# A change to a kernel

A Trainium2 kernel in Tile. Each change is traced through the code before it is run; then its result is given, and at the end why.

## The inputs

From the reference program:

~~~python
D_MODEL = 1024
BATCH = 1
SEQ = 128
DEPTH = 1
DEC_BATCH = 1
DEC_SEQ = 1024
PAST_LEN = 128
GRID_W = 64
HEAD_DIM = 64
ATTN_WIDTH = D_MODEL // 2
N_Q_HEADS = ATTN_WIDTH // HEAD_DIM
N_KV_HEADS = N_Q_HEADS // 4
KV_GROUP = N_Q_HEADS // N_KV_HEADS
AXIS_DIM = HEAD_DIM // 2
ROPE_THETA = 10000.0
ATTN_SCALE = HEAD_DIM ** -0.5
Q_BLOCK = 128
MLSTM_WIDTH = D_MODEL - ATTN_WIDTH
MLSTM_HEADS = 4
MLSTM_DK = MLSTM_WIDTH // MLSTM_HEADS
MLSTM_DV = MLSTM_DK
CHUNK = 128
D_FF = -(-8 * D_MODEL // (3 * 256)) * 256
EPS = 1e-6
F32 = jnp.float32
SPLIT_WIDTHS = [N_Q_HEADS * HEAD_DIM, N_KV_HEADS * HEAD_DIM, N_KV_HEADS * HEAD_DIM,
                MLSTM_WIDTH, MLSTM_WIDTH, MLSTM_WIDTH, MLSTM_WIDTH, 4 * MLSTM_HEADS]
N_IN = sum(SPLIT_WIDTHS)
SPLIT_POINTS = [int(v) for v in np.cumsum(SPLIT_WIDTHS)[:-1]]
kernel_name = 'hybrid_gqa_mlstm_diffusion_step'
_drawn_inputs = setup_inputs
def setup_inputs(seed: int = 0) -> dict:
    key = jax.random.key(seed)
    ks = jax.random.split(key, 24)
    nrm = lambda k, shape, s=1.0: jax.random.normal(k, shape, F32) * s
    base_gate = jnp.array([0.0, 1.0, 0.0, 1.0], F32)[:, None] * jnp.linspace(3.0, 6.0, MLSTM_HEADS, dtype=F32)[None, :]
    return {
        'x_prompt': nrm(ks[0], (BATCH, SEQ, D_MODEL)),
        'x_sample': nrm(ks[1], (DEC_BATCH, DEC_SEQ, D_MODEL)),
        'cache_k': nrm(ks[2], (DEC_BATCH, DEPTH, PAST_LEN, N_KV_HEADS, HEAD_DIM)),
        'cache_v': nrm(ks[3], (DEC_BATCH, DEPTH, PAST_LEN, N_KV_HEADS, HEAD_DIM)),
        'state_C': nrm(ks[4], (DEC_BATCH, DEPTH, 2, MLSTM_HEADS, MLSTM_DK, MLSTM_DV), 0.1),
        'state_n': nrm(ks[5], (DEC_BATCH, DEPTH, 2, MLSTM_HEADS, MLSTM_DK), 0.1),
        'state_m': nrm(ks[6], (DEC_BATCH, DEPTH, 2, MLSTM_HEADS), 0.5),
        'c': nrm(ks[7], (DEC_BATCH, D_MODEL)),
        'c_ctx': nrm(ks[8], (D_MODEL,)),
        'w_ada': nrm(ks[9], (DEPTH, D_MODEL, 6 * D_MODEL), 0.5 * D_MODEL ** -0.5),
        'b_ada': nrm(ks[10], (DEPTH, 6 * D_MODEL), 0.02),
        'norm1_w': 1.0 + nrm(ks[11], (DEPTH, D_MODEL), 0.05),
        'w_in': nrm(ks[12], (DEPTH, D_MODEL, N_IN), D_MODEL ** -0.5),
        'gate_bias': base_gate + nrm(ks[13], (DEPTH, 4, MLSTM_HEADS), 0.1),
        'q_norm_w': 1.0 + nrm(ks[14], (DEPTH, HEAD_DIM), 0.05),
        'k_norm_w': 1.0 + nrm(ks[15], (DEPTH, HEAD_DIM), 0.05),
        'mlstm_norm_w': 1.0 + nrm(ks[16], (DEPTH, MLSTM_WIDTH), 0.05),
        'w_out': nrm(ks[17], (DEPTH, D_MODEL, D_MODEL), D_MODEL ** -0.5),
        'norm2_w': 1.0 + nrm(ks[18], (DEPTH, D_MODEL), 0.05),
        'w_gu': nrm(ks[19], (DEPTH, D_MODEL, 2 * D_FF), D_MODEL ** -0.5),
        'w_down': nrm(ks[20], (DEPTH, D_FF, D_MODEL), D_FF ** -0.5),
        'final_norm_w': 1.0 + nrm(ks[21], (D_MODEL,), 0.05),
    }
def setup_inputs(seed=0):
    import zlib
    import numpy as np
    out = dict(_drawn_inputs(seed))
    spreads = {}
    factors = {'cache_k': 8.0,
     'cache_v': 8.0,
     'state_C': 8.0,
     'state_n': 8.0,
     'state_m': 8.0,
     'q_norm_w': 8.0,
     'mlstm_norm_w': 8.0,
     'norm2_w': 3.832}
    for name, (base, spread) in spreads.items():
        noise = np.random.default_rng([zlib.crc32(name.encode()), seed]).standard_normal(out[name].shape)
        drawn = base * np.exp(spread * noise) if base else spread * noise
        out[name] = __import__('jax').numpy.asarray(drawn.astype(out[name].dtype))
    for name, factor in factors.items():
        out[name] = (out[name] * factor).astype(out[name].dtype)
    return out
~~~

## The kernel

This version passes the check below. Parts that the changes do not touch are left out, as marked.

~~~python
import math
from contextlib import ExitStack
import concourse.bass as bass
import concourse.tile as tile
from concourse import mybir
from concourse._compat import with_exitstack
F32 = mybir.dt.float32
F32R = mybir.dt.float32r
F16 = mybir.dt.float16
BF16 = mybir.dt.bfloat16
I32 = mybir.dt.int32
AF = mybir.ActivationFunctionType
ALU = mybir.AluOpType
AX = mybir.AxisListType
PSUM = bass.MemoryType.PSUM
DRAM = bass.MemoryType.DRAM
P = 128
D = 1024
KD = D // P
NB = 9
NBL = 8
TOK = NB * P
NQ = 8
NKV = 2
HD = 64
NH = 4
N_IN = 2832
D_FF = 2816
NF = D_FF // P
EPS = 1e-6
# ... lines 31 to 43 stand in the diff
    mm = nc.tensor.matmul
    act = nc.scalar.activation
    dve = nc.vector
    pool = nc.gpsimd
    dma = nc.sync.dma_start
    uid = [0]
    def hot(n):
        return tc.high_priority(n)
    def nm(s):
        uid[0] += 1
        return f"{s}_{uid[0]}"
    def weave(main, side, n_main, n_side):
        due = 0.0
        for units in main:
            due += n_side / n_main * (units or 1)
            while due >= 1.0:
                next(side, None)
                due -= 1.0
    def emit(gen):
        for _ in gen:
            pass
    def chain(*gens):
        for g in gens:
            for v in g:
                yield v
# ... lines 69 to 79 left out
    w_gu = I["w_gu"][0]
    w_down = I["w_down"][0]
    cp = ctx.enter_context(tc.tile_pool(name="cp", bufs=1, reuse_waits="tile"))
    wp = ctx.enter_context(tc.tile_pool(name="wp", bufs=1, reuse_waits="tile"))
    drp = ctx.enter_context(tc.tile_pool(name="drp", bufs=1, space=DRAM, reuse_waits="tile"))
    es_b = ExitStack()
# ... lines 86 to 91 stand in the diff
    x1_d = [drp.tile([P, D], F32, name=f"x1_d{i}") for i in range(2 * CB)]
    wd_d = [drp.tile([P, 2, 2, 2, 512], F16, name=f"wd_d{j}") for j in range(NF // 2)]
    ident = cp.tile([P, P], F32, name="ident")
    dma(ident, I["k_ident"])
    def transpose(out, in_, n=P):
        nc.tensor.transpose(out, in_, ident[:n, :n])
    def bc(ap, axis, shape):
        return ap.unsqueeze(axis).to_broadcast(shape)
    def rsqrt(tp, ss, n, inv, cap=16, plus=EPS):
# ... lines 101 to 104 left out
        dve.tensor_scalar(out=v, in0=ss, scalar1=inv, scalar2=plus, op0=ALU.mult, op1=ALU.add)
        dve.tensor_scalar(out=h, in0=v.bitcast(I32), scalar1=1, scalar2=None, op0=ALU.logical_shift_right)
        dve.tensor_scalar(out=y.bitcast(I32), in0=h, scalar1=-1, scalar2=0x5F3759DF, op0=ALU.mult, op1=ALU.add)
        for _ in range(3):
            dve.tensor_tensor(out=t, in0=y, in1=y, op=ALU.mult)
            dve.scalar_tensor_tensor(out=t, in0=t, scalar=-0.5, in1=v, op0=ALU.mult, op1=ALU.mult)
            dve.scalar_tensor_tensor(out=y, in0=t, scalar=1.5, in1=y, op0=ALU.add, op1=ALU.mult)
        return y
    def sub(out, full, hi, eng):
        (dve if eng == "dve" else pool).tensor_tensor(out=out, in0=full, in1=hi, op=ALU.subtract)
# ... lines 115 to 120 left out
        raw = raw or wp.tile([P, 1024], F32, name=nm("raw"), tag="raw", bufs=2)
        hi = own[0] if own else wp.tile([P, 1024], F32R, name=nm("whi"), tag="whi", bufs=5)
# ... lines 123 to 137 left out
        ps = bank()
# ... lines 139 to 143 left out
        ps = bank()
# ... lines 145 to 193 left out
    vsc = cp.tile([P, 4], F32, name="vsc")
# ... lines 195 to 200 left out
    es_a = ExitStack()
    pA = es_a.enter_context(tc.tile_pool(name="pA", bufs=4, space=PSUM, reuse_waits="tile"))
    def bankA():
        return pA.tile([P, 512], F32, name=nm("wi"), tag="wi")
    es1 = ExitStack()
    gp = es1.enter_context(tc.tile_pool(name="gp", bufs=1, reuse_waits="tile"))
# ... lines 207 to 217 left out
    p0 = es0.enter_context(tc.tile_pool(name="p0", bufs=1, reuse_waits="tile"))
    es_w = ExitStack()
    awp = es_w.enter_context(tc.tile_pool(name="awp", bufs=1, side="right", reuse_waits="tile"))
# ... lines 221 to 236 left out
    ps = bank()
# ... lines 238 to 240 left out
    ps = bank()
# ... lines 242 to 246 left out
    act(thc, cT, AF.Tanh, scale=0.5)
# ... lines 248 to 269 left out
    def strip_products(ps, k, silp, rows, turn=0):
# ... lines 271 to 273 left out
        ps = new()
# ... lines 275 to 306 left out
    hp = ctx.enter_context(tc.tile_pool(name="hp", bufs=1, side="right", reuse_waits="tile"))
# ... lines 308 to 316 left out
    kvp = es_h.enter_context(tc.tile_pool(name="kvp", bufs=1, side="right", reuse_waits="tile"))
# ... lines 318 to 344 left out
    for c in range(NCH):
        if c > 0:
            normalise(c * CB, CB)
        for i in range(CB):
# ... lines 349 to 352 left out
            for half, ps in enumerate(xT[b] if b < 1 else transposed(b)):
                full = p0.tile([P, 4, P], F32, name=nm("full"), tag="full", bufs=3)
                for j in range(4):
                    k = half * 4 + j
                    if k in (1, 4, 7):
                        act(full[:, j, :], ps[:, j * P : (j + 1) * P], AF.Identity,
                            scale=scale1[:, k, cnd : cnd + 1], bias=shift1[:, k, cnd : cnd + 1])
# ... lines 360 to 375 left out
    def ada_rest(adp):
# ... lines 377 to 384 left out
        for u, (n, j, q, half) in enumerate(units):
# ... lines 386 to 404 left out
            pr = bank()
# ... lines 406 to 411 left out
    def linear_tok(pieces, c0, n, evac, groups=PAIRS, new=bankA):
        for grp in groups:
            banks = [new() for _ in grp]
            for k in range(KD):
                wh, wl = pieces[k // 2]
                for ps, b in zip(banks, grp):
                    c, i = divmod(b, CB)
                    sl = slice(i * P, (i + 1) * P)
                    ah, al = hTh[c][:, k, sl], hTl[c][:, k, sl]
                    mm(ps[:, :n], ah, wh[:, k % 2, c0 : c0 + n], start=(k == 0), stop=False)
                    mm(ps[:, :n], ah, wl[:, k % 2, c0 : c0 + n], start=False, stop=False)
                    mm(ps[:, :n], al, wh[:, k % 2, c0 : c0 + n], start=False, stop=(k == KD - 1))
                yield
            for ps, b in zip(banks, grp):
                evac(b, ps)
# ... lines 427 to 438 left out
        for _ in range(3):
# ... lines 440 to 446 left out
    def gate_work(mlp):
        def g1(name, dt=F32, rows=P):
            return mlp.tile([P, P + 1], dt, name=name, tag="cs", bufs=18)[0:rows, 0:P]
        one = g1("one")
# ... lines 451 to 462 left out
        ps = bank()
# ... lines 464 to 471 left out
        act(ga, ga, AF.Exp, scale=-1.0)
        dve.tensor_scalar(out=gb_, in0=ga, scalar1=1.0, scalar2=None, op0=ALU.add)
        act(gc, gb_, AF.Ln)
        act(gd, gc, AF.Exp, scale=-1.0)
# ... lines 476 to 491 left out
        for _ in range(10):
            yield
        ps = bank()
        transpose(ps[0:1, 0:P], ends[:, 0:1])
        transpose(ps[0:1, P : 2 * P], ends[:, 1:2])
        be, ae = g1("be", rows=1), g1("ae", rows=1)
# ... lines 498 to 527 left out
        for _ in range(8):
            yield
        ps = bank()
# ... lines 531 to 542 left out
        act(qw_, ai, AF.Exp, bias=nMe)
        act(qi_, NM, AF.Exp, bias=mcol[:, 0:1])
        dve.tensor_tensor(out=qe_, in0=NM, in1=bs, op=ALU.subtract)
        act(qe_, qe_, AF.Exp)
        parts = [g1(f"nmp{i}", BF16) for i in range(3)]
        dve.tensor_copy(parts[0], NM)
        dve.tensor_tensor(out=NM, in0=NM, in1=parts[0], op=ALU.subtract)
        dve.tensor_copy(parts[1], NM)
        dve.tensor_tensor(out=parts[2], in0=NM, in1=parts[1], op=ALU.subtract)
        for i in range(3):
            for d in range(2):
                dma(NM3[36 * i : 36 * i + 36, d, :], parts[i][64 * d : 64 * d + 36, :])
        for _ in range(6):
            yield
        ps = bank()
        for i, t in enumerate((ai, qw_, qi_, qe_)):
# ... lines 559 to 571 stand in the diff
        if skip:
            pool.tensor_tensor(out=xf[:, 0 : skip * nh], in0=xf[:, 0 : skip * nh], in1=bc(w, 1, [P, skip * nh, HD]), op=ALU.mult)
        if rb[1] == rb[0]:
            return
        t2 = qp.tile([P, 1024], F32, name=nm("nr1"), tag="nr0", bufs=1)[:, 0 : n * HD].rearrange("p (b h d) -> p b h d", b=nb, d=HD)
        for i, b in enumerate(range(rb[0], rb[1])):
            s4 = ss[:, b, :].rearrange("p (a f) -> p a f", a=2)
# ... lines 579 to 592 stand in the diff
        for b in (0, 4):
            norm_rope(qp, cc, ss, kall[:, b : b + 4], 4, NKV, kw, (b, b + 4))
            yield
        dma(O["new_cache_k"][0, 0], kall[:, 9])
        dma(O["new_cache_v"][0, 0], vall[:, 9])
        vm = qp.tile([P, 4], F32, name="vm")
        dve.tensor_reduce(out=vm[:, 0:1], in_=vall, axis=AX.XYZ, op=ALU.max, apply_absolute_value=True)
        for _ in range(3):
            yield
        ps = bank()
        transpose(ps[0:1, 0:P], vm[:, 0:1])
        v1 = qp.tile([1, 4], F32, name="v1")
        dve.tensor_reduce(out=v1[:, 0:1], in_=ps[0:1, 0:P], axis=AX.X, op=ALU.max)
        dve.tensor_scalar(out=v1[:, 0:1], in0=v1[:, 0:1], scalar1=2.0 ** -80, scalar2=None, op0=ALU.max)
        dve.tensor_scalar(out=v1[:, 1:2].bitcast(I32), in0=v1[:, 0:1].bitcast(I32), scalar1=0x7F800000, scalar2=None, op0=ALU.bitwise_and)
        dve.tensor_scalar(out=v1[:, 2:3].bitcast(I32), in0=v1[:, 1:2].bitcast(I32), scalar1=-1, scalar2=268 * 2 ** 23, op0=ALU.mult, op1=ALU.add)
        dve.tensor_scalar(out=v1[:, 3:4], in0=v1[:, 1:2], scalar1=2.0 ** -28, scalar2=None, op0=ALU.mult)
        for _ in range(4):
            yield
        ps = bank()
# ... lines 613 to 631 stand in the diff
    dma(mwh, I["mlstm_norm_w"][0:1, :].to_broadcast([P, 512]))
    dve.tensor_scalar(out=mwh, in0=mwh, scalar1=0.5, scalar2=None, op0=ALU.mult)
    def qcol(i, d, b, h):
        c = d * 64 + b * 4 + h
        return QT[:, i, c : c + 1]
    MB = 9
    def head_project(h, st):
# ... lines 639 to 641 left out
        next(nxt_steps)
        st["q"] = [None] * NCH
        st["b"] = [None] * NB
        def evac(b, ps):
            kt = mlp.tile([P, P], F32, name=nm("kt"), tag="kt", bufs=MB)
            act(kt, ps[:, 0:P], AF.Copy, scale=w.inv_k)
# ... lines 648 to 651 left out
            act(th, ps[:, 2 * P : 3 * P], AF.Tanh, scale=w.inv_half)
# ... lines 653 to 659 left out
        def q_group(cs):
# ... lines 661 to 668 left out
            for ps, c in zip(banks, cs):
                qT = mlp.tile([P, CT], F32, name=nm("qT"), tag="qTm", bufs=2 * NCH)
# ... lines 671 to 674 left out
        for i, _ in enumerate(linear_tok(pieces, P, 3 * P, evac)):
# ... lines 676 to 679 left out
    def head_mlstm(h, st):
        blocks = st["b"]
        states = {}
        for d in range(2):
            order = list(range(1, NB)) if d == 0 else list(range(NBL, 0, -1))
            c0 = mlp.tile([P, P + 1], F32, name=nm("cs"), tag="cs", bufs=18)
# ... lines 686 to 729 left out
        for b in range(NB):
            qTb, sd = ahead.pop(0)
            _, _, va, so = blocks[b]
# ... lines 733 to 769 left out
    def beside(*sides):
        due = [0.0] * len(sides)
        while True:
            for i, (g, rate) in enumerate(sides):
                due[i] += rate
                while due[i] >= 1.0:
                    next(g, None)
                    due[i] -= 1.0
            yield
    es_r = ExitStack()
    ada = ada_rest(es_r.enter_context(tc.tile_pool(name="adp", bufs=1, side="right", reuse_waits="tile")))
# ... lines 781 to 784 left out
    scan = head_mlstm(0, sts[0])
    weave(head_project(1, sts[1]), beside((scan, 1.15), (ada, 0.45)), 56, 56)
    emit(scan)
    scan = head_mlstm(1, sts[1])
# ... lines 789 to 793 left out
    qp = es_r.enter_context(tc.tile_pool(name="qp", bufs=1, side="right", reuse_waits="tile"))
    qw = qp.tile([P, HD], F32, name="qw")
    kw = qp.tile([P, HD], F32, name="kw")
    dma(kw, I["k_norm_w"][0:1, :].to_broadcast([P, HD]))
    dma(qw, I["q_norm_w"][0:1, :].to_broadcast([P, HD]))
    dve.tensor_scalar(out=qw, in0=qw, scalar1=HD ** -0.5, scalar2=None, op0=ALU.mult)
    def tables(w):
        cc = qp.tile([P, NBL, HD], F32, name=nm("cc"), tag="cc")
        ss = qp.tile([P, NBL, HD], F32, name=nm("ss"), tag="ss")
        dma(cc, I["k_cos"].rearrange("(b p) d -> p b d", p=P))
        dma(ss, I["k_sin"].rearrange("(b p) d -> p b d", p=P))
        pool.tensor_tensor(out=cc, in0=cc, in1=bc(w, 1, [P, NBL, HD]), op=ALU.mult)
        s5 = ss.rearrange("p b (a g f) -> p b a g f", a=2, g=2)
        w4 = w.rearrange("p (a g f) -> p a g f", a=2, g=2)
        for g in range(2):
            pool.tensor_tensor(out=s5[:, :, :, g], in0=s5[:, :, :, g], in1=bc(w4[:, :, 1 - g], 1, [P, NBL, 2, 16]), op=ALU.mult)
        return cc, ss
    cc, ss = tables(kw)
    kwork = chain(k_work(qp, cc, ss, kw), bound_h2())
    scan = head_mlstm(2, sts[2])
    weave(head_project(3, sts[3]), beside((scan, 1.15), (kwork, 0.55)), 56, 56)
    emit(scan)
    emit(kwork)
    scan = head_mlstm(3, sts[3])
# ... lines 818 to 832 stand in the diff
            n = len(grp) * P
            ps = bank()
            for j, i in enumerate(grp):
                transpose(ps[:, j * P : (j + 1) * P], kall[:, i].rearrange("p h d -> p (h d)"))
            for kv in range(NKV):
                own = slice(64 * kv, 64 * kv + 64)
                far = slice(64 - 64 * kv, 128 - 64 * kv)
                src = ps[own, 0:n]
                hi = kst[kv][own, 0, cs]
                nc.scalar.copy(hi, src)
                nc.scalar.copy(kst[kv][far, 1, cs], src)
# ... lines 844 to 855 stand in the diff
        dve.tensor_scalar(out=v, in0=v, scalar1=vsc[:, 0:1], scalar2=None, op0=ALU.mult)
        dve.tensor_copy(vs[:, i0 : i0 + 5, :, 0], v)
# ... lines 858 to 936 stand in the diff
        return ap2.tile([P, 4, P], F32, name=nm("oT"), tag="oT", bufs=3)
# ... lines 938 to 944 stand in the diff
    fp = ctx.enter_context(tc.tile_pool(name="fp", bufs=1, side="right", reuse_waits="tile"))
    def a_tiles():
        return (hp.tile([P, KD, CT], F32R, name=nm("aTh"), tag="b2"),
                hp.tile([P, KD, CT], F32R, name=nm("aTl"), tag="b3"))
    def new_x1(c, tag):
        x1 = hp.tile([P, CB, D], F32, name=nm("x1"), tag=tag)
        for i in range(CB):
            if c > 0:
                dma(x1[:, i, :], x1_d[(c - 1) * CB + i])
        return [x1[:, i, :] for i in range(CB)]
    def gate_bc(idx, c, n):
        cs = slice(n * 512, (n + 1) * 512)
        gl = ft.tile([P, 512], F32, name=nm("gl"), tag="gl", bufs=1)
        dma(gl, g_d[idx, 1:2, cs].to_broadcast([P, 512]))
        if c > 0:
            return lambda b: gl
        gx = ft.tile([P, 512], F32, name=nm("gx"), tag="gx", bufs=1)
        dma(gx, g_d[idx, 0:1, cs].to_broadcast([P, 512]))
        return lambda b: gx if b == 0 else gl
    def t2():
        return ft.tile([P, 512], F32, name=nm("t2"), tag="t2", bufs=3)
    def add_gated(x1, ps, g, n, eng=dve, inv=None):
# ... lines 967 to 972 left out
        eng.tensor_tensor(out=x1[:, cs], in0=x1[:, cs], in1=t, op=ALU.add)
    def three_blocks(lhs, pieces, nk, done):
        for grp in ((0,), (1, 2)):
# ... lines 976 to 987 left out
    def out_pieces(half, own=None):
        ws = []
        for n in range(2):
            pieces = []
            for j in range(2):
# ... lines 993 to 995 left out
                own = None
            ws.append(pieces)
        return ws
    def out_gates():
        gs = []
        for n in range(2):
            gl = ft.tile([P, 512], F32, name=nm("gl"), tag=("gl", "gx")[n], bufs=1)
            dma(gl, g_d[0, 1:2, n * 512 : (n + 1) * 512].to_broadcast([P, 512]))
            gs.append(gl)
        return gs
    def out_block(ws, n, th, tl):
        ps = bank()
# ... lines 1008 to 1013 left out
    def prefill(x1, gs, gx):
# ... lines 1015 to 1028 left out
        for grp in order:
            parts = {}
            for b in grp:
# ... lines 1032 to 1039 left out
                psv = ps.rearrange("p (j x) -> p j x", j=4)
# ... lines 1041 to 1059 left out
    def attn_out(c, a, oT, gs, gx=None, ready=None, then=None, ahead=None):
        ws = None
        x1 = a["x1"]
# ... lines 1063 to 1094 left out
    def stats(rows):
        s1 = fp.tile([P, CB], F32, name=nm("s1"), tag="s1", bufs=3)
        for i, x in enumerate(rows):
            jk = ft.tile([P, D], BF16, name=nm("jk"), tag="t2", bufs=3)
            act(jk, x, AF.Square, accum_out=s1[:, i : i + 1])
        r = rsqrt(fp, s1[:, 0 : len(rows)], len(rows), 1.0 / D, CB)
        return [r[:, i : i + 1] for i in range(len(rows))]
    def norm2(c, a, i):
        x1 = a["x1"][i]
        if "h2" not in a:
            a["h2"] = a_tiles() if c == 0 else hp.tile([P, 2, KD, CT], F16, name=nm("h2"), tag=f"b{4 + c}")
# ... lines 1106 to 1108 left out
        both = ap2.tile([P, KD, P], F32, name=nm("fl"), tag="pr", bufs=2)
        cnd = 0 if c * CB + i == 0 else 1
        for half in range(2):
            with hot(800):
                y = fp.tile([P, 512], F32, name=nm("y"), tag="y", bufs=2)
                act(y, x1[:, half * 512 : (half + 1) * 512], AF.Copy, scale=r)
                ps = bank()
                for j in range(4):
                    transpose(ps[:, j * P : (j + 1) * P], y[:, j * P : (j + 1) * P])
# ... lines 1118 to 1124 stand in the diff
                        out=full[:, j, :], in0=ps[:, j * P : (j + 1) * P],
                        scalar1=sc[:, k, cnd : cnd + 1], scalar2=sh[:, k, cnd : cnd + 1],
                        op0=ALU.mult, op1=ALU.add)
                oh = th[:, half * 4 : half * 4 + 4, i * P : (i + 1) * P]
                nc.scalar.copy(oh, full)
                sub(tl[:, half * 4 : half * 4 + 4, i * P : (i + 1) * P], full, oh.bitcast(F32) if c == 0 else oh, "pool" if c == 0 else "dve")
            if c == 1 and half == 1:
                dma(x1_d[i], x1)
            yield True
    def gate_up_pair(a, fs):
        a["early"] = []
        for f in fs:
            ps = bank()
            ws = []
            a["early"].append((ps, ws))
            for j, off in enumerate((0, D_FF)):
                src = w_gu[:, off + f * P : off + (f + 1) * P].rearrange("(k p) n -> p k n", p=P)
                wh, wl = load_piece([(full_view, src)], (KD, P))
                ws.append((wh, wl))
# ... lines 1144 to 1151 left out
    def gate_up(a, f0, nf):
        th, tl = a["h2"]
        acts = a["act"] = []
        early = a.pop("early", [])
        for f in range(f0, f0 + nf):
            if early:
                ps, ws = early.pop(0)
                last = bank()
                for j, (wh, wl) in enumerate(ws):
                    products(last[:, P * j : P * j + P], wh, wl, th[:, :, 2 * P : CT], tl[:, :, 2 * P : CT])
                    yield 2
                parts = [(slice(0, 2 * P), ps[:, 0 : 2 * P], ps[:, 2 * P : 4 * P]),
                         (slice(2 * P, CT), last[:, 0:P], last[:, P : 2 * P])]
            else:
                pg, pu = bank(), bank()
                for off, ps in ((0, pg), (D_FF, pu)):
                    src = w_gu[:, off + f * P : off + (f + 1) * P].rearrange("(k p) n -> p k n", p=P)
                    wh, wl = load_piece([(full_view, src)], (KD, P))
                    products(ps[:, 0:CT], wh, wl, th, tl)
                    yield 6
                parts = [(slice(0, CT), pg[:, 0:CT], pu[:, 0:CT])]
            tn = fp.tile([P, CT], F32, name=nm("tn"), tag="tn", bufs=2)
            for cs, g, u in parts:
                act(tn[:, cs], g, AF.Tanh, scale=0.5)
                dve.scalar_tensor_tensor(out=tn[:, cs], in0=tn[:, cs], scalar=1.0, in1=u, op0=ALU.add, op1=ALU.mult)
                dve.tensor_tensor(out=tn[:, cs], in0=tn[:, cs], in1=g, op=ALU.mult)
            hl = hlp.tile([P, 2, CT], F32R, name=nm("hl"), tag="hl", bufs=5)
            ah, al = hl[:, 0], hl[:, 1]
            nc.scalar.copy(ah, tn)
            sub(al, tn, ah.bitcast(F32), "pool")
            acts.append((ah, al))
    def down(c, a, f0, nf, n):
        g = gate_bc(1, c, n)
        acts = a["act"]
        pieces = []
        for j in range(0, nf, 2):
            m = min(2, nf - j)
            rows = w_down[(f0 + j) * P : (f0 + j + m) * P, n * 512 : (n + 1) * 512].rearrange("(a p) n -> p a n", p=P)
            pieces.append(load_piece([(full_view, rows)], (m, 512)))
        yield from three_blocks(
            lambda k, i: (acts[k][0][:, i * P : (i + 1) * P], acts[k][1][:, i * P : (i + 1) * P]),
            pieces, nf, lambda i, ps: add_gated(a["x1"][i], ps, g(c * CB + i), n, pool))
    def finish(c, a):
        x1 = a["x1"]
        fw = []
        for n in range(2):
            fw.append(ft.tile([P, 512], F32, name=nm("fw"), tag=("gl", "gx")[n], bufs=1))
            dma(fw[n], I["final_norm_w"][n * 512 : (n + 1) * 512].rearrange("(o n) -> o n", o=1).to_broadcast([P, 512]))
        rs = stats(x1)
        for i in range(CB):
            r = rs[i]
            for n in range(2):
                v = x1[i][:, n * 512 : (n + 1) * 512]
                dve.scalar_tensor_tensor(out=v, in0=v, scalar=r, in1=fw[n], op0=ALU.mult, op1=ALU.mult)
            dma(yrow(c * CB + i), x1[i])
            yield
    cur = {"x1": new_x1(0, "b4")}
    gs = out_gates()
    gx = []
    gx_all = wp.tile([P, D], F32, name="gx_all", tag="raw", bufs=2)
    dma(gx_all, g_d[0, 0:1, :].to_broadcast([P, D]))
    for n in range(2):
        gx.append(gx_all[:, n * 512 : (n + 1) * 512])
    oT0 = oT
    es_x = ExitStack()
    xp = es_x.enter_context(tc.tile_pool(name="xp", bufs=1, side="right", reuse_waits="tile"))
    spare = (xp.tile([P, 1024], F32R, name="xhi"), xp.tile([P, 1024], F32R, name="xlo"), xp.tile([P, 1024], F32, name="xraw"))
    side = chain(prefill(cur["x1"], gs, gx),
                 attn_out(0, cur, oT0, gs, gx, done, lambda i: norm2(0, cur, i),
# ... lines 1221 to 1227 stand in the diff
                break
    oT = []
    att = attention(1, oT, set())
    due = 0.0
    for i, _ in enumerate(side):
        if i >= 6:
            due += 0.3
            while due >= 1.0:
                next(att)
                due -= 1.0
    es_x.close()
    es_hl = ExitStack()
    hlp = es_hl.enter_context(tc.tile_pool(name="hlp", bufs=1, side="right", reuse_waits="tile"))
    def groups(c, a, lst):
        for f0, nf in lst:
            yield from gate_up(a, f0, nf)
            yield from down(c, a, f0, nf, 0)
            yield from down(c, a, f0, nf, 1)
    def split_down():
        def load(f):
            t = hp.tile([P, 3, 1024], F32, name=nm("wdt"), tag=f"b{2 + f % 2}")
# ... lines 1249 to 1251 left out
        for f in range(NF):
            t = ahead.pop(0)
            if f + 1 < NF:
                ahead.append(load(f + 1))
            yield
            raw, v = t[:, 0], wds[:, f, :]
            act(t[:, 2].bitcast(BF16)[:, 0:1024], raw, AF.Abs, accum_out=v[:, 0:1])
            powers(v, P)
            yield
            o = t[:, 1].bitcast(F16).rearrange("p (n h x) -> p n h x", n=2, h=2)
# ... lines 1262 to 1266 left out
    class Piece:
        def __init__(self, f, own=None):
# ... lines 1269 to 1281 left out
        def scales(self):
            v = self.v
            ps = bank()
            mm(ps[:, 0:2], ones, v[:, 0:2], start=True, stop=True)
            e = v[:, 0:2]
            bits = e.bitcast(I32)
            dve.tensor_scalar(out=e, in0=ps[:, 0:2], scalar1=2.0 ** -40, scalar2=None, op0=ALU.max)
            dve.tensor_scalar(out=bits, in0=bits, scalar1=0x7F800000, scalar2=None, op0=ALU.bitwise_and)
            dve.tensor_scalar(out=bits, in0=bits, scalar1=1, scalar2=None, op0=ALU.logical_shift_right)
            dve.tensor_scalar(out=bits, in0=bits, scalar1=1, scalar2=127 * 2 ** 22, op0=ALU.mult, op1=ALU.add)
            dve.tensor_scalar(out=bits, in0=bits, scalar1=0x7F800000, scalar2=None, op0=ALU.bitwise_and)
            dve.tensor_scalar(out=v[:, 2:4].bitcast(I32), in0=bits, scalar1=-1, scalar2=268 * 2 ** 23, op0=ALU.mult, op1=ALU.add)
            dve.tensor_scalar(out=v[:, 4:6], in0=e, scalar1=2.0 ** -14, scalar2=h2s[:, 1:2], op0=ALU.mult, op1=ALU.mult)
            dve.tensor_scalar(out=v[:, 6:7], in0=v[:, 4:5], scalar1=0.5, scalar2=None, op0=ALU.mult)
        def convert(self):
            self.w = []
            for j, raw in enumerate(self.raw):
                t = wp.tile([P, 2, 1024], F16, name=nm("wpair"), tag="whi", bufs=5)
                sc = self.v[:, 2 + j : 3 + j]
                act(t[:, 0], raw, AF.Copy, scale=sc)
                dve.scalar_tensor_tensor(out=t[:, 1], in0=raw, scalar=sc, in1=t[:, 0], op0=ALU.mult, op1=ALU.subtract)
                self.w.append(tuple(t[:, i].rearrange("p (k n) -> p k n", k=KD) for i in range(2)))
# ... lines 1304 to 1340 stand in the diff
    pieces = [first] + [Piece(f) for f in range(1, NF)]
    pieces[1].load()
    pieces[1].measure()
    pieces[2].load()
    h6 = [(t["h2"][:, 0], t["h2"][:, 1]) for t in (one, two)]
    x6 = one["x1"] + two["x1"]
    emit(finish(0, cur))
    g6 = []
    for n in range(2):
        gl = ft.tile([P, 512], F32, name=nm("gl"), tag=("gl", "gx")[n], bufs=1)
        dma(gl, g_d[1, 1:2, n * 512 : (n + 1) * 512].to_broadcast([P, 512]))
        g6.append(gl)
    wd_steps = split_down()
    for _ in range(4):
        next(wd_steps)
    def new_group(f0, nf):
        return {"f0": f0, "nf": nf, "a": [], "hl": [], "st": fp.tile([P, 2 * nf], F32, name=nm("gst"), tag=f"gst{nf}", bufs=1)}
    def gate_up6(g):
        for i in range(g["nf"]):
            f = g["f0"] + i
# ... lines 1361 to 1397 left out
        dve.tensor_reduce(out=m[:, 0:1], in_=g["st"], axis=AX.X, op=ALU.max)
        ps = bank()
# ... lines 1400 to 1403 left out
        ps = bank()
# ... lines 1405 to 1436 left out
    def groups6(grps):
        held = None
        for g in grps:
# ... lines 1440 to 1466 left out
            held = g
# ... lines 1468 to 1473 left out
    for b in range(2 * CB):
        st = fp.tile([P, 4], F32, name=nm("st"), tag="fst", bufs=4)
# ... lines 1476 to 1488 left out
        act(lo, lo, AF.Copy, scale=r)
# ... lines 1490 to 1535 left out
~~~

## The check

Each version is built for the chip and then run in the instruction-level simulator with its race detector on. The run must end, and the outputs must be finite and agree with the reference within bounds. A version can fail by a data race, a semaphore race, a deadlock, NaN or inf, wrong values, a read of memory that it has not written, or a refusal by the build. The simulator fills memory that was never written with NaN and refuses most reads of bytes that still belong to an earlier tile. Tile gives a tile its slot at its first write; tiles of one tag take their slots in the order in which the code first writes them, while other ready work may be reordered; a deadlock over slots is found when the kernel is built.

## Change 1, to the kernel above

~~~diff
--- before.py
+++ after.py
@@ -31,13 +31,12 @@
 CB = 3
 NCH = NB // CB
 CT = CB * P
-GROUPS = [(0, 4), (4, 4), (8, 4), (12, 5), (17, 5)]
+GROUPS = [(0, 4), (4, 4), (8, 4), (12, 4), (16, 3), (19, 3)]
 SIX = [(0, 10), (10, 8), (18, 4)]
-NH6 = 2
+SLOTS = 30
 PAIRS = [(0, 1), (2, 3), (4,), (5, 6), (7, 8)]
-SLOTS = 30
-QFIRST = [(0, 1), (2,), (3,)]
-QREST = [(4,), (5, 6), (7, 8)]
+QFIRST = [(0, 1), (2,)]
+QREST = [(3, 4), (5, 6), (7, 8)]
 @with_exitstack
 def hybrid_step(ctx: ExitStack, tc: tile.TileContext, I: dict, O: dict):
     nc = tc.nc
@@ -86,6 +85,7 @@
     psum = {"mm": es_b.enter_context(tc.tile_pool(name="pB", bufs=4, space=PSUM, reuse_waits="tile"))}
     def bank():
         return psum["mm"].tile([P, 512], F32, name=nm("mm"), tag="mm")
+    q_of = {}
     q_d = [drp.tile([P, 512], F32, name=f"q_d{b}") for b in range(NB)]
     hm_d = drp.tile([TOK, 512], F32, name="hm_d")
     g_d = drp.tile([2, 2, D], F32, name="g_d")
@@ -559,13 +559,13 @@
             transpose(ps[:, i * P : (i + 1) * P], t)
         dve.tensor_copy(QT, ps.rearrange("p (t x) -> p t x", t=4))
         yield
-    def norm_rope(qp, cc, ss, x, nb, nh, w, rb):
+    def norm_rope(qp, cc, ss, x, nb, nh, w, rb, eng=dve):
         skip = nb - (rb[1] - rb[0])
         n = nb * nh
         sq = qp.tile([P, 1024], F32, name=nm("nr0"), tag="nr0", bufs=1)[:, 0 : n * HD].rearrange("p (h d) -> p h d", d=HD)
         xf = x.rearrange("p b h d -> p (b h) d")
         act(sq, xf, AF.Square)
-        ssum = qp.tile([P, 16], F32, name=nm("nrs"), tag="nrs", bufs=2)[:, :n]
+        ssum = qp.tile([P, 16], F32, name=nm("nrs"), tag="nrs", bufs=1)[:, :n]
         dve.tensor_reduce(out=ssum, in_=sq, axis=AX.X, op=ALU.add)
         r = rsqrt(qp, ssum, n, 1.0 / HD)
         pool.tensor_tensor(out=xf, in0=xf, in1=bc(r, 2, [P, n, HD]), op=ALU.mult)
@@ -579,14 +579,14 @@
             x4 = x[:, skip + i].rearrange("p h (a f) -> p h a f", a=2)
             t4 = t2[:, skip + i].rearrange("p h (a f) -> p h a f", a=2)
             for f in range(2):
-                dve.tensor_tensor(
+                eng.tensor_tensor(
                     out=t4[:, :, :, 16 * f : 16 * f + 16],
                     in0=x4[:, :, :, 16 - 16 * f : 32 - 16 * f],
                     in1=bc(s4[:, :, 16 * f : 16 * f + 16], 1, [P, nh, 2, 16]),
                     op=ALU.mult)
         m = nb - skip
         pool.tensor_tensor(out=x[:, skip:], in0=x[:, skip:], in1=bc(cc[:, rb[0] : rb[1], :], 2, [P, m, nh, HD]), op=ALU.mult)
-        dve.tensor_tensor(out=x[:, skip:], in0=x[:, skip:], in1=t2[:, skip:], op=ALU.add)
+        eng.tensor_tensor(out=x[:, skip:], in0=x[:, skip:], in1=t2[:, skip:], op=ALU.add)
     def k_work(qp, cc, ss, kw):
         norm_rope(qp, cc, ss, kall[:, 9:10], 1, NKV, kw, (0, 0))
         yield
@@ -613,19 +613,24 @@
         mm(ps[:, 0:2], one1, v1[:, 2:4], start=True, stop=True)
         dve.tensor_copy(vsc[:, 0:2], ps[:, 0:2])
         yield
-    def evac_q(qp, cc, ss, qw):
+    def evac_q(qp, cc, ss, qw, new, eng):
         held = {}
         def evac(b, ps):
             grp = next(g for g in QFIRST + QREST if b in g)
+            nb = len(grp)
             if b == grp[0]:
-                held["t"] = qp.tile([P, 2, NQ, HD], F32, name=nm("qraw"), tag="qraw", bufs=2)
+                held["t"] = new(grp)
             qr = held["t"]
             act(qr[:, b - grp[0]], ps.rearrange("p (h d) -> p h d", d=HD), AF.Copy, scale=vsc[:, 2:3])
+            q_of[b] = qr[:, b - grp[0]].rearrange("p h d -> p (h d)")
             if b == grp[-1]:
-                nb = len(grp)
-                norm_rope(qp, cc, ss, qr[:, 0:nb], nb, NQ, qw, (max(grp[0], 1) - 1, grp[-1]))
-                for i, bb in enumerate(grp):
-                    dma(q_d[bb], qr[:, i].rearrange("p h d -> p (h d)"))
+                norm_rope(qp, cc, ss, qr[:, 0:nb], nb, NQ, qw, (max(grp[0], 1) - 1, grp[-1]), eng)
+                for bb in grp:
+                    if bb in (1, 2):
+                        pool.tensor_copy(q_spare[bb - 1], q_of[bb])
+                        q_of[bb] = q_spare[bb - 1]
+                    elif bb > 0:
+                        pool.dma_start(q_d[bb], q_of[bb])
         return evac
     mlp = es1.enter_context(tc.tile_pool(name="mlp", bufs=1, reuse_waits="tile"))
     mwh = mlp.tile([P, 512], F32, name="mwh")
@@ -818,15 +823,11 @@
     cc, ss = tables(qw)
     w_q = groups_in[NH].pairs()
     dve.tensor_copy(vsc[:, 2:3], groups_in[NH].inv)
-    ev_q = evac_q(qp, cc, ss, qw)
-    weave(linear_tok(w_q, 0, 512, ev_q, QFIRST), scan, 24, 60)
-    emit(scan)
-    es1.close()
-    es_a.close()
-    es_b.close()
     big = [hp.tile([P, KD * CT], F32R, name=f"kst{kv}", tag=f"b{kv}") for kv in range(NKV)]
     kst = [t[:, 0 : 2 * (NB + 1) * P].rearrange("p (t n) -> p t n", t=2) for t in big]
     mix_spare = [t[:, 2 * (NB + 1) * P :].rearrange("p (k x) -> p k x", k=4) for t in big]
+    q_spare = [t[:, 2 * (NB + 1) * P :].bitcast(F32) for t in big]
+    q_first = hp.tile([P, CB, NQ, HD], F32, name="q_first", tag="b2")
     def key_stacks():
         for grp in ((0, 1, 2, 3), (4, 5, 6, 7), (8, 9)):
             cs = slice(grp[0] * P, (grp[-1] + 1) * P)
@@ -844,12 +845,16 @@
                 sub(kst[kv][far, 0, cs], src, hi.bitcast(F32), "dve")
                 sub(kst[kv][own, 1, cs], src, hi.bitcast(F32), "dve")
             yield
-    es_at = ExitStack()
-    es_p = ExitStack()
+    ev_q = evac_q(qp, cc, ss, qw, lambda grp: q_first[:, grp[0] : grp[-1] + 1], dve)
+    weave(linear_tok(w_q, 0, 512, ev_q, QFIRST), beside((scan, 3.0), (key_stacks(), 0.2)), 16, 16)
+    es_a.close()
+    es_at, es_p = ExitStack(), ExitStack()
+    for name, bufs in (("po", 1), ("S", 1)):
+        psum[name] = es_p.enter_context(tc.tile_pool(name="p" + name, bufs=bufs, space=PSUM, reuse_waits="tile"))
+    emit(scan)
+    es1.close()
     ap = es_at.enter_context(tc.tile_pool(name="ap", bufs=1, reuse_waits="tile"))
     ap2 = es_at.enter_context(tc.tile_pool(name="ap2", bufs=1, reuse_waits="tile"))
-    for name, bufs in (("mm", 4), ("po", 1), ("S", 1)):
-        psum[name] = es_p.enter_context(tc.tile_pool(name="p" + name, bufs=bufs, space=PSUM, reuse_waits="tile"))
     vs = ap.tile([P, 10, NKV, 2, HD], F16, name="vs")
     for i0 in (0, 5):
         v = vall[:, i0 : i0 + 5]
@@ -858,79 +863,127 @@
         sub(vs[:, i0 : i0 + 5, :, 1], v, vs[:, i0 : i0 + 5, :, 0], "pool")
     def attention(c, oT, done, ha=200, hv=200):
         late = []
-        for i in range(CB):
-            b = c * CB + i
-            nk = 1 if b == 0 else NB
+        qrs = {}
+        def load_q(b):
+            qrs[b] = ap.tile([P, NQ * HD], F32, name=nm("qr"), tag="qr", bufs=1)
+            dma(qrs[b], q_d[b])
+        def turned(b):
+            if b < CB:
+                q = q_of[b]
+            else:
+                q = qrs.pop(b)
+            qT = ap.tile([P, NQ, P], F32R, name=nm("qT"), tag="qT", bufs=1)
+            ps = bank()
+            for j in range(4):
+                transpose(ps[:, j * P : (j + 1) * P], q[:, j * P : (j + 1) * P])
+            psv = ps.rearrange("p (j x) -> p j x", j=4)
+            qv = qT.rearrange("p (j g) x -> p j g x", g=2)
+            for g in range(2):
+                own = slice(64 * g, 64 * g + 64)
+                far = slice(64 - 64 * g, 128 - 64 * g)
+                nc.scalar.copy(qv[own, :, g, :], psv[own])
+                sub(qv[far, :, g, :], psv[own], qv[own, :, g, :].bitcast(F32), "dve")
+            return qT
+        def values(i, j, nk, kv, rhs):
+            if j == 0:
+                oT.append(new_oT())
+            with hot(hv):
+                po = psum["po"].tile([P, 512], F32, name=nm("po"), tag="po")
+                for n in range(nk):
+                    v = vs[:, NB if nk == 1 else n, kv].rearrange("p t d -> p (t d)")
+                    for t in range(2):
+                        mm(po[:, 0:256], v, rhs(t, n), start=(n == 0 and t == 0), stop=(n == nk - 1 and t == 1))
+                ol = ap2.tile([64, 256], F32, name=nm("ol"), tag="ol", bufs=1)
+                act(ol, po[64:128, 0:256], AF.Copy, scale=vsc[64:128, 1:2])
+                for g in range(2):
+                    dve.scalar_tensor_tensor(out=oT[i][64 * g : 64 * g + 64, j, :],
+                                             in0=po[0:64, g * P : (g + 1) * P], scalar=vsc[0:64, 1:2],
+                                             in1=ol[:, g * P : (g + 1) * P], op0=ALU.mult, op1=ALU.add)
+            if j == 3:
+                done.add(i)
+        def prob_tiles():
+            return (ap2.tile([P, 3, CT], F32, name=nm("pr"), tag="pr", bufs=2),
+                    ap2.tile([P, 3, CT], F16, name=nm("ph"), tag="ph", bufs=2),
+                    ap2.tile([P, 3, CT], F16, name=nm("pl"), tag="pl", bufs=2))
+        def turned_probs():
+            return (ap2.tile([P, 2, NB, P], F16, name=nm("phT"), tag="phT", bufs=2),
+                    ap2.tile([P, 2, NB, P], F16, name=nm("plT"), tag="plT", bufs=2))
+        dma_t = nc.sync.dma_start_transpose
+        def prompt_heads(qT):
+            S = psum["S"].tile([P, 3, 512], F32, name=nm("S"), tag="S")
+            for h in range(NQ):
+                for t in range(2):
+                    mm(S[:, h // 4, h % 4 * P : (h % 4 + 1) * P], qT[:, h, :], kst[h // 4][:, t, NB * P : (NB + 1) * P],
+                       start=(t == 0), stop=(t == 1))
+            Sv = S[:, 0:2, :].rearrange("p n (h x) -> p (n h) x", x=P)
+            phT, plT = turned_probs()
+            pr, ph, pl = (t.rearrange("p a b -> p (a b)")[:, 0 : NQ * P] for t in prob_tiles())
+            p3 = pr.rearrange("p (h x) -> p h x", x=P)
+            st = ap.tile([P, 2, NQ], F32, name="st8")
+            dve.tensor_reduce(out=st[:, 0], in_=Sv, axis=AX.X, op=ALU.max, negate=True)
+            dve.tensor_tensor(out=p3, in0=Sv, in1=bc(st[:, 0], 2, [P, NQ, P]), op=ALU.add)
+            act(pr, pr, AF.Exp)
+            dve.tensor_reduce(out=st[:, 1], in_=p3, axis=AX.X, op=ALU.add)
+            dve.reciprocal(st[:, 0], st[:, 1])
+            dve.tensor_scalar(out=st[:, 1], in0=st[:, 0], scalar1=2.0 ** 14, scalar2=None, op0=ALU.mult)
+            dve.tensor_tensor(out=p3, in0=p3, in1=bc(st[:, 1], 2, [P, NQ, P]), op=ALU.mult)
+            nc.scalar.copy(ph, pr)
+            sub(pl, pr, ph, "dve")
+            hT8, lT8 = (t.rearrange("p a n x -> p (a n) x")[:, 0:NQ] for t in (phT, plT))
+            dma_t(hT8, ph)
+            dma_t(lT8, pl)
+            for j in range(4):
+                late.append(lambda j=j: values(0, j, 1, j // 2, lambda t, n: (hT8, lT8)[t][:, 2 * j : 2 * j + 2, :]))
+        blocks = list(range(c * CB, (c + 1) * CB))
+        qTs = {}
+        with hot(ha):
+            if c > 0:
+                load_q(blocks[0])
+            qTs[blocks[0]] = turned(blocks[0])
+        yield
+        for i, b in enumerate(blocks):
             with hot(ha):
-                qr = ap.tile([P, NQ, HD], F32, name=nm("qr"), tag="qr", bufs=1)
-                nc.scalar.dma_start(qr.rearrange("p h d -> p (h d)"), q_d[b])
-                qT = ap.tile([P, NQ, P], F32R, name=nm("qT"), tag="qT", bufs=1)
-                flat = qr.rearrange("p h d -> p (h d)")
-                ps = bank()
-                for j in range(4):
-                    transpose(ps[:, j * P : (j + 1) * P], flat[:, j * P : (j + 1) * P])
-                psv = ps.rearrange("p (j x) -> p j x", j=4)
-                qv = qT.rearrange("p (j g) x -> p j g x", g=2)
-                for g in range(2):
-                    own = slice(64 * g, 64 * g + 64)
-                    far = slice(64 - 64 * g, 128 - 64 * g)
-                    nc.scalar.copy(qv[own, :, g, :], psv[own])
-                    sub(qv[far, :, g, :], psv[own], qv[own, :, g, :].bitcast(F32), "dve")
-            yield
+                if b == 0:
+                    prompt_heads(qTs[b])
+                    qTs[1] = turned(1)
+            yield
+            if b == 0:
+                continue
+            qT = qTs[b]
             for h in range(NQ):
+                kv = h // 4
+                if h % 2 == 0:
+                    while len(late) > 1:
+                        late.pop(0)()
                 with hot(ha):
-                    kv = h // 4
                     if h % 2 == 0:
-                        phT = ap2.tile([P, 2, NB, P], F16, name=nm("phT"), tag="phT", bufs=2)
-                        plT = ap2.tile([P, 2, NB, P], F16, name=nm("plT"), tag="plT", bufs=2)
-                    pr = ap2.tile([P, 3, CT], F32, name=nm("pr"), tag="pr", bufs=2)
-                    ph = ap2.tile([P, 3, CT], F16, name=nm("ph"), tag="ph", bufs=2)
-                    pl = ap2.tile([P, 3, CT], F16, name=nm("pl"), tag="pl", bufs=2)
+                        phT, plT = turned_probs()
+                    pr, ph, pl = prob_tiles()
                     st = ap.tile([P, 4], F32, name=nm("st"), tag="st", bufs=4)
-                    if b == 0:
-                        prv, phv, plv = pr[:, 0:1, 0:P], ph[:, 0:1, 0:P], pl[:, 0:1, 0:P]
-                        parts, w, c0 = 1, P, NB * P
-                    else:
-                        prv, phv, plv = pr, ph, pl
-                        parts, w, c0 = 3, CT, 0
                     S = psum["S"].tile([P, 3, 512], F32, name=nm("S"), tag="S")
-                    for n in range(parts):
+                    for n in range(3):
                         for t in range(2):
-                            mm(S[:, n, 0:w], qT[:, h, :], kst[kv][:, t, c0 + n * w : c0 + (n + 1) * w], start=(t == 0), stop=(t == 1))
-                    Sv = S[:, 0:parts, 0:w]
+                            mm(S[:, n, 0:CT], qT[:, h, :], kst[kv][:, t, n * CT : (n + 1) * CT], start=(t == 0), stop=(t == 1))
+                    Sv = S[:, :, 0:CT]
                     dve.tensor_reduce(out=st[:, 0:1], in_=Sv, axis=AX.XY, op=ALU.max, negate=True)
-                    act(prv, Sv, AF.Exp, bias=st[:, 0:1], accum_out=st[:, 1:2])
+                    act(pr, Sv, AF.Exp, bias=st[:, 0:1], accum_out=st[:, 1:2])
                     dve.reciprocal(st[:, 2:3], st[:, 1:2])
                     dve.tensor_scalar(out=st[:, 3:4], in0=st[:, 2:3], scalar1=2.0 ** 14, scalar2=None, op0=ALU.mult)
-                    act(phv, prv, AF.Copy, scale=st[:, 3:4])
-                    dve.scalar_tensor_tensor(out=plv, in0=prv, scalar=st[:, 3:4], in1=phv, op0=ALU.mult, op1=ALU.subtract)
-                    dma_t = nc.sync.dma_start_transpose
-                    dma_t(phT[:, h % 2, 0:nk, :], phv.rearrange("p a b -> p (a b)"))
-                    dma_t(plT[:, h % 2, 0:nk, :], plv.rearrange("p a b -> p (a b)"))
+                    act(ph, pr, AF.Copy, scale=st[:, 3:4])
+                    dve.scalar_tensor_tensor(out=pl, in0=pr, scalar=st[:, 3:4], in1=ph, op0=ALU.mult, op1=ALU.subtract)
+                    dma_t(phT[:, h % 2, :, :], ph.rearrange("p a b -> p (a b)"))
+                    dma_t(plT[:, h % 2, :, :], pl.rearrange("p a b -> p (a b)"))
+                    if h == 4 and c > 0 and b + 1 in blocks:
+                        load_q(b + 1)
+                    if h == NQ - 1 and b + 1 in blocks:
+                        qTs[b + 1] = turned(b + 1)
                 yield
-                if late and h % 2 == 1:
-                    late.pop()()
-                    yield
                 if h % 2 == 1:
-                    def values(phT=phT, plT=plT, kv=kv, nk=nk, b=b, i=i, j=h // 2):
-                        if j == 0:
-                            oT.append(new_oT())
-                        with hot(hv):
-                            po = psum["po"].tile([P, 512], F32, name=nm("po"), tag="po")
-                            for n in range(nk):
-                                vi = 9 if b == 0 else n
-                                v = vs[:, vi, kv].rearrange("p t d -> p (t d)")
-                                mm(po[:, 0:256], v, phT[:, :, n, :], start=(n == 0), stop=False)
-                                mm(po[:, 0:256], v, plT[:, :, n, :], start=False, stop=(n == nk - 1))
-                            ol = ap2.tile([64, 256], F32, name=nm("ol"), tag="ol", bufs=1)
-                            act(ol, po[64:128, 0:256], AF.Copy, scale=vsc[64:128, 1:2])
-                            for g in range(2):
-                                dve.scalar_tensor_tensor(out=oT[i][64 * g : 64 * g + 64, j, :],
-                                                         in0=po[0:64, g * P : (g + 1) * P], scalar=vsc[0:64, 1:2],
-                                                         in1=ol[:, g * P : (g + 1) * P], op0=ALU.mult, op1=ALU.add)
-                        if j == 3:
-                            done.add(i)
-                    late.append(values)
+                    for _ in range(2 if len(late) > 2 else 1):
+                        if late:
+                            late.pop(0)()
+                            yield
+                    late.append(lambda i=i, j=h // 2, kv=kv, two=(phT, plT): values(i, j, NB, kv, lambda t, n: two[t][:, :, n, :]))
         late.pop()()
         yield
     def new_oT():
@@ -938,7 +991,10 @@
     oT = []
     done = set()
     att = attention(0, oT, done, 200, 100)
-    weave(linear_tok(w_q, 0, 512, ev_q, QREST, bank), chain(key_stacks(), att), 24, 11)
+    next(att)
+    next(att)
+    ev_q = evac_q(qp, cc, ss, qw, lambda grp: qp.tile([P, 2, NQ, HD], F32, name=nm("qraw"), tag="qraw", bufs=2), pool)
+    weave(linear_tok(w_q, 0, 512, ev_q, QREST, bank), att, 24, 9)
     es_r.close()
     es_h.close()
     ft = ctx.enter_context(tc.tile_pool(name="ft", bufs=1, side="right", reuse_waits="tile"))
@@ -1118,7 +1174,7 @@
                 full = both[:, half * 4 : half * 4 + 4]
                 for j in range(4):
                     k = half * 4 + j
-                    if j == 0 and c == 0:
+                    if j < 3 and c == 0:
                         act(full[:, j, :], ps[:, j * P : (j + 1) * P], AF.Identity, scale=sc[:, k, cnd : cnd + 1], bias=sh[:, k, cnd : cnd + 1])
                         continue
                     dve.tensor_scalar(
@@ -1221,7 +1277,7 @@
                           gate_up_pair(cur, range(2))))
     due = 0.0
     for _ in att:
-        due += 0.7
+        due += 1.0
         while due >= 1.0:
             due -= 1.0
             if next(side, None) is False:
@@ -1304,37 +1360,41 @@
         def fold(self):
             v = self.v
             dve.tensor_scalar(out=v[:, 7:8], in0=v[:, 4:5], scalar1=v[:, 5:6], scalar2=wds[:, self.f, 3:4], op0=ALU.mult, op1=ALU.mult)
-    main = groups(0, cur, GROUPS[:2])
+    def alternate(a, b):
+        while True:
+            u, v = next(a, a), next(b, b)
+            if u is a and v is b:
+                return
+            yield
+    one = {"x1": new_x1(1, "b6")}
+    oT1, oT2 = oT, []
+    second = alternate(chain(attn_out(1, one, oT1, out_gates()), *[norm2(1, one, i) for i in range(CB)]),
+                       attention(2, oT2, set()))
+    main = groups(0, cur, GROUPS[:-1])
     for _ in range(4):
         next(main)
-    weave(main, att, 18 * 8 - 24, 42)
+    weave(main, chain(att, second), 18 * 19 - 24, 88)
     emit(att)
-    one = {"x1": new_x1(1, "b6")}
-    emit(attn_out(1, one, oT, out_gates()))
-    oT = []
-    att = attention(2, oT, set())
-    weave(groups(0, cur, GROUPS[2:4]), chain(*[norm2(1, one, i) for i in range(CB)], att), 18 * 9, 48)
-    emit(att)
+    emit(second)
     two = {"x1": new_x1(2, "b0")}
-    emit(attn_out(2, two, oT, out_gates()))
     f0, nf = GROUPS[-1]
-    n2 = chain(*[norm2(2, two, i) for i in range(CB)])
-    weave(gate_up(cur, f0, nf), n2, 12 * nf, 7)
-    emit(n2)
+    last = chain(attn_out(2, two, oT2, out_gates()), *[norm2(2, two, i) for i in range(CB)])
+    weave(chain(gate_up(cur, f0, nf), down(0, cur, f0, nf, 0)), last, 15 * nf, 16)
+    emit(last)
     first = Piece(0, lambda: wp.tile([P, 1024], F32, name=nm("braw"), tag="raw", bufs=2))
-    emit(down(0, cur, f0, nf, 0))
     for i, _ in enumerate(down(0, cur, f0, nf, 1)):
         if i == 0:
             first.load()
         elif i == 1:
             first.measure()
+        elif i == 2:
+            first.scales()
         elif i == 3:
-            first.scales()
-        elif i == 4:
             first.convert()
     es_hl.close()
     es_at.close()
     es_p.close()
+    es_b.close()
     one["x1"] = new_x1(1, "b1")
     bp = ctx.enter_context(tc.tile_pool(name="bp", bufs=1, reuse_waits="tile"))
     psum["mm"] = ctx.enter_context(tc.tile_pool(name="p8", bufs=8, space=PSUM, reuse_waits="tile"))
~~~

### Trace

1. Hunks in order.
 - Constants: GROUPS, QFIRST and QREST change; NH6 goes.
 - `q_of` is added.
 - norm_rope takes `eng`; tag `nrs` drops to one slot.
 - evac_q takes `new` and `eng`, copies blocks 1 and 2 to `q_spare`, and stores later blocks to `q_d` on Pool.
 - kst, `q_spare` and `q_first` (tag b2) are made before QFIRST, and key_stacks is woven into QFIRST.
 - pA closes before `emit(scan)`; `po` and `S` open then, and pB stays to the end.
 - attention is rewritten: prompt_heads, turned, values, load_q.
 - QREST runs with Pool norm_rope.
 - norm2 moves work to ACT; the side rate is 1.0.
 - The tail alternates attn_out(1) with attention(2), and es_b closes late.

2. Constants. GROUPS counts 4+4+4+4+3+3 = 22 = NF, with starts 0, 4, 8, 12, 16, 19. The largest group is 4, under the 5 slots of `hl`. QFIRST and QREST cover 0..8 once each. NH6 has no printed use.

3. PSUM space. pB has 4 banks and pA 4. After `es_a.close()`, `po` takes 1 and `S` takes 3 (3 x 512 fp32), so 8 in all. At the end es_p and then es_b close before `p8` takes 8. Does the scan call bankA after pA is closed? Its allocating lines are left out; the printed lines show bankA only as linear_tok's default.

4. QFIRST weave. Two groups of 8 yields give 16 calls of `beside`. At 0.2 per call key_stacks steps at calls 5, 10 and 15, its three groups, so all of kst is emitted. Could kst writes wait for a holder of b0 or b1 that QFIRST still reads? The key transposes hold at most 3 of 4 pB banks, while QFIRST uses 2 + 1 banks of pA, so its matmuls can finish and release the holder.

5. q_first on b2, 3 x 8 x 64 x 4 = 6144 B inside a 12288 B slot. If b2 held an operand of QREST, turned(0) would wait on QREST while its bank comes first in tag order, a cycle. The lines that give the hT tiles their tags are left out. Nothing printed puts QREST's operands there, so this stays open but unsupported.

6. norm_rope indices. Group (0,1): rb = (0,1), skip = 1, so block 0 is only scaled. Group (2,): rb = (1,2), skip 0. Group (3,4): rb = (2,4). Group (7,8): rb = (6,8), inside 8 rows. On Pool all operands are SBUF (`qr`, `t2`, tables), so the rule of the Trainium skill that GpSimd cannot access PSUM is kept. The PSUM evacuation stays on ACT.

7. Who writes q before it is read? Block 0 is read straight from q_first, written in QFIRST. Blocks 1 and 2 come from `q_spare`, written by Pool copies in the same evac. `q_of[b]` is replaced after the copy, before attention is called. Blocks 3..8 go to `q_d` by Pool DMA in QREST, and load_q reads only b >= 3, after QREST is emitted. The DRAM tiles carry the dependency. `q_d[0..2]` has no reader.

8. prompt_heads. Eight heads write S[:, h//4, (h%4)*128 ...], four groups per bank. Each start clears the bits of its bank. The skill's PSUM page says `first_mm` clears bits, not data; each two-matmul group ends before the next begins, so finished columns stay. `S[:, 0:2]` merges (n h) with stride 128 since 512 = 4 x 128. The tensor_tensor has one PSUM input, which is legal. Scratch is 1024 of 1152 columns. hT8 is 8 of 18 planes, so head h lands in plane h; pair j reads planes 2j, 2j+1 with value group j//2 and value block 9.

9. `late` and phT slots. After the prompt, late holds 4. At b=1, h=0, three are emitted; at h=1 the fourth, then pair 0 is appended. The third phT tile, at h=2, reuses the prompt's slot after all its readers are emitted. At h=3 pair 0 is emitted before h=4 reuses its slot. At b=2, h=0 the new tile takes pair 2's slot, emitted at the previous h=7. The last `late.pop()` leaves none.

10. qT and qr with one slot each. turned(b+1) is emitted at h=7 after that head's score matmuls, and load_q at h=4 after turned(b). turned(1) follows prompt_heads. Every reader of the old tile precedes the new first write.

11. q_spare shares bytes with mix_spare: both are columns 2560..3071 of the kst tiles. Could a mix_spare write be emitted before turned(2) reads q_spare[1]? att yields: two nexts, then 24 x 9/24 = 9 steps, reaching b=1, h=5. In the next loop att yields at the late pop and at h=6, with one side step each, and then h=7 emits turned(2). So two prefill steps come first. turned(1) is already emitted.

12. Whether those two steps write mix_spare is in prefill's left-out lines. Tile orders both accesses because the tile is the same, so there is no race; only a value overwrite is possible, and it is not shown.

13. a_tiles on b2 needs q_first's release: its last readers are turned(0) and the two Pool copies, all emitted before. That matches the purpose of q_spare, and suggests b2 was chosen knowingly over other tags.

14. Tail. `alternate` returns only when both generators end. attention(2) takes oT slots as a fourth tile while oT1 is read: its first values call comes at its seventh step, and the write waits for attn_out(1), which takes banks of `mm`, not `po`. attn_out's left-out allocations cannot be checked. `two` takes b0 after attention(2) is emitted; x1 of `one` on b1 is after that too. first.load, measure, scales, convert stay in order at i = 0..3; three_blocks' yield count is left out, but nf = 3 with two groups of blocks and two pieces gives four if it yields per piece.

15. norm2's ACT Identity with scale and bias computes the same as the two-op tensor_scalar it replaces, on PSUM input, legal for ScalarE.

16. Forecast. No printed line gives a certain fault. The riskiest new access is turned(2)'s read of q_spare[1] against mix_spare; then the b2 slot. The blocks and slots that can be run by hand close, turned(1) and turned(0) by emission order. A pass is the likelier outcome, with wrong values or a slot deadlock as the remaining risk.

Verdict before the run: it passes the check (chance of passing: 68 in 100).

### Result

The version deadlocked.

~~~text
DeadlockException: Deadlock detected!
Tile fw_15454 (needed by I-15455, InstDMACopy from kernel.py::1532) is waiting for a slot of tag 'b4' of pool 'hp' (bufs=1); all of that tag's slots are held by x1_1200_5637.
Tile x1_2160_10593 (needed by I-10594, InstDMACopy from kernel.py::1009) is waiting for a slot of tag 'b0' of pool 'hp' (bufs=1); all of that tag's slots are held by kst0_4577.
Tile wdt_2300_11246 (needed by I-11247, InstDMACopy from kernel.py::1305) is waiting for a slot of tag 'b2' of pool 'hp' (bufs=1); all of that tag's slots are held by aTh_1382_6544.
Tile wdt_2301_11248 (needed by I-11249, InstDMACopy from kernel.py::1305) is waiting for a slot of tag 'b3' of pool 'hp' (bufs=1); all of that tag's slots are held by aTl_1383_6545.
Tile gl_1518_7340 (needed by I-7341, InstDMACopy from kernel.py::1014) is waiting for a slot of tag 'gl' of pool 'ft' (bufs=1); all of that tag's slots are held by gl_1458_6941.
Tile gx_1519_7342 (needed by I-7343, InstDMACopy from kernel.py::1018) is waiting for a slot of tag 'gx' of pool 'ft' (bufs=1); all of that tag's slots are held by gl_1459_6943.
Tile qr_1744_8501 (needed by I-8502, InstDMACopy from kernel.py::869) is waiting for a slot of tag 'qr' of pool 'ap' (bufs=1); all of that tag's slots are held by qr_1592_7701.
Tile mm_1558_7522 (needed by I-7524, InstMatmult from kernel.py::1037) is waiting for a slot of tag 'mm' of pool 'pB' (bufs=4); all of that tag's slots are held by mm_1526_7356, mm_1530_7395, mm_1531_7396, mm_1549_7464.
Tile whi_1615_7806 (needed by I-7809, InstTensorCopy from kernel.py::126) is waiting for a slot of tag 'whi' of pool 'wp' (bufs=5); all of that tag's slots are held by whi_1544_7453, whi_1547_7459, whi_1577_7597, whi_1583_7651, whi_1603_7732.
Tile raw_1633_7926 (needed by I-7929, InstDMACopy from kernel.py::125) is waiting for a slot of tag 'raw' of pool 'wp' (bufs=2); all of that tag's slots are held by raw_1614_7805, raw_1628_7873.
[cut]
~~~

## Why change 1 failed

Another version passed the same check. Against the failing version (the hunks that bear on the fault; 4 others are left out):

~~~diff
--- before.py
+++ after.py
@@ -1368,7 +1371,10 @@
             yield
     one = {"x1": new_x1(1, "b6")}
     oT1, oT2 = oT, []
-    second = alternate(chain(attn_out(1, one, oT1, out_gates()), *[norm2(1, one, i) for i in range(CB)]),
+    gs12 = [t.bitcast(F32) for t in (big[kv][:, 2 * (NB + 1) * P :] for kv in range(NKV))]
+    for n in range(2):
+        dma(gs12[n], g_d[0, 1:2, n * 512 : (n + 1) * 512].to_broadcast([P, 512]))
+    second = alternate(chain(attn_out(1, one, oT1, gs12), *[norm2(1, one, i) for i in range(CB)]),
                        attention(2, oT2, set()))
     main = groups(0, cur, GROUPS[:-1])
     for _ in range(4):
@@ -1378,7 +1384,10 @@
     emit(second)
     two = {"x1": new_x1(2, "b0")}
     f0, nf = GROUPS[-1]
-    last = chain(attn_out(2, two, oT2, out_gates()), *[norm2(2, two, i) for i in range(CB)])
+    gs2 = [big[1][:, n * 512 : (n + 1) * 512].bitcast(F32) for n in range(2)]
+    for n in range(2):
+        dma(gs2[n], g_d[0, 1:2, n * 512 : (n + 1) * 512].to_broadcast([P, 512]))
+    last = chain(attn_out(2, two, oT2, gs2), *[norm2(2, two, i) for i in range(CB)])
     weave(chain(gate_up(cur, f0, nf), down(0, cur, f0, nf, 0)), last, 15 * nf, 16)
     emit(last)
     first = Piece(0, lambda: wp.tile([P, 1024], F32, name=nm("braw"), tag="raw", bufs=2))
~~~

The argument in `second = alternate(chain(attn_out(1, one, oT1, out_gates()), ...` runs `out_gates()` at once, before any of `main`. It writes one tile each to the one-slot tags `gl` and `gx`: the message's holders `gl_1458_6941` and `gl_1459_6943`.

`main` then reaches `down`, whose `g = gate_bc(1, c, n)` asks for `gl` and `gx` again (`gl_1518_7340`, `gx_1519_7342`). Those slots come free only after attn_out(1)'s reads of its gates, emitted later in the weave.

Likely the ring closes over PSUM. `down`'s accumulations hold `mm` banks until `add_gated` gets its gate. `mm_1558` waits with all four banks held, and attn_out(1)'s banks come later in that tag. The `whi`, `raw`, `qr`, `b0`, `b2`, `b3` and `b4` lines are likely consequences.

The rule comes from the check's text and the message: a tag's tiles get slots in first-write order, and a slot stays taken until its tile's accesses are done.

The repair puts the gates in kst columns (`gs12`, and `gs2` for the same pattern in `last`), so in these two weaves `gl` and `gx` serve `gate_bc` alone. That is a cure.

The older kernel ran `emit(attn_out(1, one, oT, out_gates()))` to its end, with no `gate_bc` between write and last read.

On a chip. The build stops while the instructions are being ordered, so no program exists and nothing reaches a chip.

The trace in hindsight. Step 14 went wrong. It covered the tail with `oT`, `b0` and `b1`, and excused the rest with "attn_out's left-out allocations cannot be checked". The allocations that decide are printed: `out_gates` and `gate_bc` both use `tag=("gl", "gx")[n]` or `tag="gl"`/`"gx"` with `bufs=1`, and a call's argument is evaluated when the generator is built.

Listing each one-slot tag over `weave(main, chain(att, second), 18 * 19 - 24, 88)` would have shown it. Group 0 has 24 units left before its first `down`, about six side steps, all spent in or after attention(1), while the gates were already written.

Step 13 is also weak: "suggests b2 was chosen knowingly" closes a question by intent. Step 16's "No printed line gives a certain fault" falls with step 14: the clash over `gl` and `gx` stands in printed lines, and the risks that step ranks highest, `q_spare` and the b2 slot, are not the one that struck. Step 11's doubt about `q_spare` against `mix_spare` is not run, and no printed hunk of the passing version settles it. The message does not name it.

To carry over. When a change weaves two generators that ran one after the other, list every one-slot tag that both use, and note that an argument such as `out_gates()` writes its tiles when the generator is built, before the other side's tiles of that tag.
